# A change to a kernel

A Trainium2 kernel in raw Bass. Each change is traced through the code before it is run; then its result is given, and at the end why.

## The inputs

From the reference program:

~~~python
D_MODEL = 1024
BATCH = 1
SEQ = 1024
DEPTH = 1
HEAD_DIM = 64
BLK = 128
CONV_CH = D_MODEL // 4
CONV_K = 31
SWA_HEADS = 4
SWA_KV_HEADS = 2
SWA_WINDOW = 128
RET_HEADS = 4
RET_QK = 64
RET_V = 128
NSA_HEADS = 4
NSA_CMP_LEN = 32
NSA_CMP_STRIDE = 16
NSA_CMP_HIDDEN = 256
NSA_SLC_LEN = 64
NSA_TOPN = 8
NSA_WINDOW = 512
NSA_FORCE = 1e4
N_EXPERTS = 64
TOP_K = 6
N_GROUPS = 8
TOPK_GROUPS = 4
D_EXPERT = D_MODEL // 4
ROUTE_SCALE = 2.5
MOE_BLK = 128
N_BRANCH = 4
ALPHA = (2 * DEPTH) ** 0.25
BETA = (8 * DEPTH) ** -0.25
LN_EPS = 1e-5
NEG_INF = -1e30
IN_WIDTHS = (
    2 * CONV_CH,
    SWA_HEADS * HEAD_DIM, SWA_KV_HEADS * HEAD_DIM, SWA_KV_HEADS * HEAD_DIM,
    RET_HEADS * RET_QK, RET_HEADS * RET_QK, RET_HEADS * RET_V, RET_HEADS * RET_V,
    NSA_HEADS * HEAD_DIM,
    HEAD_DIM, HEAD_DIM, HEAD_DIM, HEAD_DIM, HEAD_DIM, HEAD_DIM,
    3 * NSA_HEADS,
    N_BRANCH * D_MODEL,
)
kernel_name = 'hybrid_conv_swa_retention_nsa_moe_deepnorm'
~~~

The reference program's inputs, by name, type and shape:

~~~text
x: float32 [1, 1024, 1024]
w_in: float32 [1, 1024, 7308]
conv_dw: float32 [1, 31, 256]
conv_db: float32 [1, 256]
conv_ln_g: float32 [1, 256]
conv_ln_b: float32 [1, 256]
swa_sink: float32 [1, 4]
ret_gn_g: float32 [1, 512]
ret_gn_b: float32 [1, 512]
nsa_pe_k: float32 [1, 32, 64]
nsa_w1_k: float32 [1, 2048, 256]
nsa_w2_k: float32 [1, 256, 64]
nsa_pe_v: float32 [1, 32, 64]
nsa_w1_v: float32 [1, 2048, 256]
nsa_w2_v: float32 [1, 256, 64]
p_conv: float32 [1, 256, 1024]
p_swa: float32 [1, 256, 1024]
p_ret: float32 [1, 512, 1024]
p_nsa: float32 [1, 256, 1024]
w_out: float32 [1, 1024, 1024]
ln1_g: float32 [1, 1024]
ln1_b: float32 [1, 1024]
router_w: float32 [1, 64, 1024]
router_b: float32 [1, 64]
moe_wg: float32 [1, 64, 1024, 256]
moe_wu: float32 [1, 64, 1024, 256]
moe_wd: float32 [1, 64, 256, 1024]
sh_wg: float32 [1, 1024, 256]
sh_wu: float32 [1, 1024, 256]
sh_wd: float32 [1, 256, 1024]
ln2_g: float32 [1, 1024]
ln2_b: float32 [1, 1024]
~~~

## The kernel

This version passes the check below. Parts that the changes do not touch are left out, as marked.

~~~python
from contextlib import ExitStack
import numpy as np
import concourse.bass as bass
from concourse import mybir
F32, F32R, I32 = mybir.dt.float32, mybir.dt.float32r, mybir.dt.int32
ALU, ACT, AX = mybir.AluOpType, mybir.ActivationFunctionType, mybir.AxisListType
P = 128
D = 1024
S = 1024
KD = D // P
NT = S // P
HALF = 512
# ... lines 13 to 16 left out
E, NG, TOPG, TOPK, FE = 64, 8, 4, 6, 256
# ... lines 18 to 29 left out
IN_NAMES = ['x', 'w_in', 'conv_dw', 'conv_db', 'conv_ln_g', 'conv_ln_b', 'swa_sink', 'ret_gn_g', 'ret_gn_b',
            'nsa_pe_k', 'nsa_w1_k', 'nsa_w2_k', 'nsa_pe_v', 'nsa_w1_v', 'nsa_w2_v', 'p_conv', 'p_swa', 'p_ret',
            'p_nsa', 'w_out', 'ln1_g', 'ln1_b', 'router_w', 'router_b', 'moe_wg', 'moe_wu', 'moe_wd',
            'sh_wg', 'sh_wu', 'sh_wd', 'ln2_g', 'ln2_b']
O_CONV, O_SQ, O_SK, O_SV, O_RQ, O_RK, O_RV, O_RG, O_NQ = 0, 512, 768, 896, 1024, 1280, 1536, 2048, 2560
O_KC, O_KS, O_VS, O_KW, O_VW, O_GT, O_MG = 2816, 2944, 3008, 3072, 3136, 3200, 3212
# ... lines 36 to 87 left out
def chunk_list():
# ... lines 89 to 96 left out
    gates = [('merge', (j, b), one(O_MG + b * D + j * P)) for j in range(KD) for b in range(4)]
    out += ret(0) + gates[:9] + ret(1)
    out += [('swa_q', c, pairs(O_SQ + c * 64, O_SQ + c * 64 + 128)) for c in range(2)]
    out += [('swa_k', 0, one(O_SK)), ('swa_v', 0, one(O_SV))]
    out += gates[9:12]
# ... lines 102 to 104 left out
    return out + gates[12:]
# ... lines 106 to 223 left out
        fill('vsvw', g)
    adv(1)
    fill('pe')
    adv(6)
    for l in range(0, CMP_LEN, HID_STEP):
        items.append(('hidden', l))
        adv(1)
    items.append(('hidden_t',))
    adv(1)
    items.append(('compress',))
    adv(1)
    for n in range(NT):
        items.append(('cmp_score', n))
        adv(3)
        fill('cmp', n)
    attention(NSA, (last - state['q']) / (len(NSA) - 2))
    adv(last)
    return items
SCHEDULE = schedule()
def bcast(ap, axis, n):
    ap = ap.unsqueeze(axis)
    shape = list(ap.shape)
    shape[axis] = n
    return ap.broadcast_to(shape)
class Order:
    def __init__(self, eng, sem):
        self.eng, self.sem, self.n = eng, sem, 0
    def after(self, ins):
# ... lines 252 to 258 stand in the diff
            return ctx.enter_context(nc.sbuf_tensor(name, shape, dt))
        cst = sb('a_const', [P, c_ap.shape[1]])
        def const(name):
            at, width = c_at[name]
            return cst[:, at:at + width]
        ident = const('ident')
        x_hi, x_lo = sb('x_hi', [P, KD, S], F32R), sb('x_lo', [P, KD, S], F32R)
        w_hi, w_lo = sb('w_hi', [P, 2, KD, P], F32R), sb('w_lo', [P, 2, KD, P], F32R)
        w_raw = sb('w_raw', [P, 2, KD, P])
        gate_out = sb('gate_out', [P, 2, HALF])
        reg_a_at = nc.sbuf_base
        reg_a, reg_b, reg_s = sb('reg_a', [P, 8 * 1024]), sb('reg_b', [P, 8 * 1024]), sb('reg_s', [P, 5 * 1024])
        state, o_stats = sb('state', [P, 2, P]), sb('o_stats', [P, 16, 6])
        o_mv, o_rstd = sb('o_mv', [P, 16, 2]), sb('o_rstd', [P, 16])
        hid = sb('hid', [P, 4, 64])
        k_cmp, v_cmp = sb('k_cmp', [P, 64]), sb('v_cmp', [64, DH])
        w2k, w2v = sb('w2k', [P, 2, P]), sb('w2v', [P, 2, DH])
        cs = sb('cs', [P, 2, 4, NCMP])
        c_max, c_sum = sb('c_max', [P, 4]), sb('c_sum', [P, 4])
        c_all = sb('c_all', [P, 65])
        imp, imp_top, imp_cut = sb('imp', [P, NSLC]), sb('imp_top', [P, 8]), sb('imp_cut', [P, NSLC])
        gate_n = sb('gate_n', [P, NT, 12])
        sel_pen = sb('sel_pen', [P, NT, NSLC])
        out_t = sb('out_t', [P, 2, 2, P])
        conv_n = sb('conv_n', [34, 256])
        conv_p = sb('conv_p', [P, 2, 34])
        pe_n, pe_t = sb('pe_n', [32, P]), sb('pe_t', [P, 32])
        sink8 = sb('sink8', [P, 4])
        m_raw, m_neg, den, e_sink = sb('m_raw', [P, SLOTS]), sb('m_neg', [P, SLOTS]), sb('den', [P, SLOTS]), sb('e_sink', [P, SLOTS])
# ... lines 288 to 298 left out
        x_nat = view(reg_a, 0, NT, D)
# ... lines 300 to 346 left out
        W = work_at
        work = [nc.alloc_sbuf_tensor_at(f'work{i}', [P, KD * S], F32, offset=W + 4 * KD * S * i)[:, :] for i in range(2)]
        merged, w_out = (w.rearrange('p (k s) -> p k s', k=KD) for w in work)
# ... lines 350 to 359 left out
        y_raw = lambda a, b, cols: w_out[:, a:b, cols] if b <= KD else merged[:, a - 2:b - 2, cols]
        PIECES = [(a, b, slice(h * HALF, (h + 1) * HALF)) for h in range(2) for a, b in SPLIT]
        p_hi_ready, p_lo_ready, y_hi_ready, y_lo_ready, b_order = (
            keep(n) for n in ('p_hi_ready', 'p_lo_ready', 'y_hi_ready', 'y_lo_ready', 'b_order'))
        p_lo_first = keep('p_lo_first')
        p_in, g_in = ([keep(f'{n}{i}') for i in range(2)] for n in ('p_in', 'g_in'))
# ... lines 366 to 385 left out
        X_PIECES = [(0, 0, 2), (0, 2, 4), (0, 4, 6), (0, 6, 8), (1, 0, 4), (1, 4, 8)]
        def raw_total(c):
            return sum(16 * len(CHUNKS[k][2]) for k in range(c % 2, c + 1, 2))
        @block.sync
        def _(sp):
            at, width = c_at['ident']
            sp.dma_start(ident, c_ap[:, at:at + width]).then_inc(ident_in, 16)
            def load(c):
                for dst, src, width in CHUNKS[c][2]:
                    sp.dma_start(w_raw[:, c % 2, :, dst:dst + width],
                                 d['w_in'][0, :, src:src + width].rearrange('(k p) n -> p k n', p=P)
                                 ).then_inc(w_in_s[c % 2], 16)
            def load_first(part):
                ks = slice(4 * part, 4 * part + 4)
                for dst, src, width in CHUNKS[0][2]:
                    sp.dma_start(w_raw[:, 0, ks, dst:dst + width],
                                 d['w_in'][0, 512 * part:512 * part + 512, src:src + width].rearrange(
                                     '(k p) n -> p k n', p=P)).then_inc(w_in_s[0] if part else w_first_in, 16)
            for i, (h, a, b) in enumerate(X_PIECES):
                sp.dma_start(x_nat[:, 4 * h:4 * h + 4, a * P:b * P],
                             d['x'][0, h * HALF:(h + 1) * HALF, a * P:b * P].rearrange('(n p) d -> p n d', p=P)
                             ).then_inc(x_in[i], 16)
                if i in (1, 3):
                    load_first(i // 2)
                if i == 5:
                    load(1)
            for c in range(2, NCH):
                if c == 2:
                    sp.dma_start(cst[:, width:], c_ap[:, width:]).then_inc(const_in, 16)
# ... lines 415 to 420 stand in the diff
                    sp.wait_ge(p_lo_first, 1)
                elif j > 2:
                    sp.wait_ge(p_lo_ready, j - 2)
                for (a, b), name in zip(SPLIT, ('p_conv', 'p_swa', 'p_ret', 'p_nsa')):
                    sp.dma_start(p_raw[j % 2][:, a:b, :], d[name][0, :, cols].rearrange('(c p) n -> p c n', p=P)
                                 ).then_inc(p_in[j % 2], 16)
            def gate(j, h):
                if j:
                    sp.wait_ge(half_merged, 2 * j + h - 1)
                sp.dma_start(g_sb[:, h, :, :], gates[j, :, :, h * HALF:(h + 1) * HALF].rearrange('b p s -> p b s')
                             ).then_inc(g_in[h], 16)
            def piece(i):
                a, b, cols = PIECES[i]
                sp.dma_start(y_raw(a, b, cols), yt[a:b, :, cols].rearrange('c p s -> p c s')).then_inc(piece_in[i], 16)
            sp.wait_ge(half_done, 2 * NCH)
            weights(0)
            sp.wait_ge(conv_stored, 16)
            piece(0)
            for i in range(2):
                sp.wait_ge(tile_stored[i], 16 * (NT + NT // 4))
            piece(1)
            sp.wait_ge(ret_stored, 32)
            piece(2)
            piece(3)
            for i in range(4, 7):
                piece(i)
            weights(1)
            sp.wait_ge(pv_done, ALL_PV)
# ... lines 449 to 455 left out
            for j in range(1, KD):
# ... lines 457 to 460 left out
                if 2 <= j < 6:
                    k = 2 * (j - 2)
                    sp.wait_ge(y_lo_ready, 8)
                    sp.dma_start(w_out[:, k:k + 2, :], d['w_out'][0, k * P:(k + 2) * P, :].rearrange('(k p) n -> p k n', p=P)
                                 ).then_inc(wo_in, 16)
        @block.gpsimd
        def _(pool):
# ... lines 468 to 476 left out
            pool.dma_start(sink8[:, :], d['swa_sink'].broadcast_to([P, 4])).then_inc(small_in, 16)
            pool.dma_start(gn_g[:, :, :], d['ret_gn_g'].broadcast_to([P, 512]).rearrange('p (a b) -> p a b', b=P)).then_inc(gn_in, 16)
            pool.dma_start(gn_b[:, :, :], d['ret_gn_b'].broadcast_to([P, 512]).rearrange('p (a b) -> p a b', b=P)).then_inc(gn_in, 16)
# ... lines 480 to 490 left out
            for item in SCHEDULE:
# ... lines 492 to 497 left out
                if item[0] == 'conv_out':
                    pool.wait_ge(conv_fin, 1)
                    pool.dma_start(yt[0:2].rearrange('c p s -> p c s'), conv_y).then_inc(conv_stored, 16)
                elif item[0] == 'ret_store':
                    pair = item[1]
                    pool.wait_ge(fill_out, 4 * pair + 4)
                    pool.dma_start(yt[4 + 2 * pair:6 + 2 * pair].rearrange('c p s -> p c s'),
                                   RET[pair]['out']).then_inc(ret_stored, 16)
                elif item[0] == 'out':
# ... lines 507 to 509 left out
                    if kind == 'swa':
                        for e in range(2):
                            pool.dma_start(yt[2 + e].rearrange('(c d) s -> d c s', c=2)[:, :, n * P:(n + 1) * P],
                                           out_t[64 * e:64 * e + 64, n % 2]).then_inc(tile_stored[n % 2], 16)
                    else:
                        pool.dma_start(yt[8:10, :, n * P:(n + 1) * P].rearrange('c p s -> p c s'),
# ... lines 516 to 531 left out
        def _(pe):
# ... lines 533 to 738 left out
            for j in range(KD):
# ... lines 740 to 742 left out
                for h in range(2):
                    if j:
                        pe.wait_ge(half_merged, 2 * j + h - 1)
                    for b, (lo, hi) in enumerate(SPLIT):
# ... lines 747 to 754 left out
                        ins.then_inc(y_done, 1)
        @block.scalar
        def _(act):
            order = Order(act, act_order)
            def half(c, h):
                kind, i, _ = CHUNKS[c]
                act.wait_ge(half_done, 2 * c + h + 1)
                if kind == 'merge':
# ... lines 763 to 767 left out
                    act.dma_start(gates[i[0], i[1], :, h * HALF:(h + 1) * HALF], gate_out[:, m % 2, :]
# ... lines 769 to 900 left out
            def p_high(j):
                act.wait_ge(p_in[j % 2], 64 * (j // 2 + 1))
                if j >= 2:
                    act.wait_ge(y_done, 8 * (j - 1))
                act.activation(p_hi[j % 2][:, :, :], p_raw[j % 2][:, :, :], ACT.Copy).then_inc(p_hi_ready, 1)
            for i, (a, b, cols) in enumerate(PIECES):
                if i == 0:
                    continue
                act.wait_ge(piece_in[i], 16)
# ... lines 910 to 915 left out
        def _(dve):
# ... lines 917 to 920 left out
            for item in SCHEDULE:
# ... lines 922 to 941 left out
                elif what == 'conv_h':
# ... lines 943 to 947 left out
                    for c in range(2):
                        body = conv_h[:, c, CONV_K - 1:]
                        order.after(dve.scalar_tensor_tensor(body, conv_gate[:, c, :], 1.0, body, ALU.add, ALU.mult))
                elif what == 'tap':
                    k = item[1]
                    for c in range(2):
                        if k == 0:
                            ins = dve.tensor_scalar(conv_y[:, c, :], conv_h[:, c, 0:S], conv_p[:, c, 0:1],
                                                    conv_p[:, c, 31:32], ALU.mult, ALU.add)
                        else:
                            dve.wait_ge(taps_done, 2 * k - 1 + c)
                            ins = dve.scalar_tensor_tensor(conv_y[:, c, :], conv_h[:, c, k:k + S], conv_p[:, c, k:k + 1],
                                                           conv_y[:, c, :], ALU.mult, ALU.add)
# ... lines 961 to 968 left out
                elif what == 'conv_var':
# ... lines 970 to 972 left out
                    for c in range(2):
                        ins = dve.tensor_scalar(conv_y[:, c, :], conv_y[:, c, :], conv_p[:, c, 32:33],
                                                conv_p[:, c, 33:34], ALU.mult, ALU.add)
                    ins.then_inc(conv_norm, 1)
                elif what == 'conv_out':
                    dve.wait_ge(conv_th, 1)
                    dve.wait_ge(conv_norm, 1)
                    dve.scalar_tensor_tensor(conv_y, conv_gate, 1.0, conv_y, ALU.add, ALU.mult).then_inc(conv_fin, 1)
# ... lines 981 to 995 left out
                elif what == 'ret_b':
# ... lines 997 to 1003 left out
                    else:
                        for e in range(2):
                            rows = slice(64 * e, 64 * e + 64)
                            dve.scalar_tensor_tensor(state[rows, e, :], state[rows, e, :],
                                                     const('chunk_decay')[rows, pair:pair + 1], kv[rows, :],
                                                     ALU.mult, ALU.add)
# ... lines 1010 to 1013 left out
                elif what == 'ret_norm':
# ... lines 1015 to 1032 left out
                    for table, op in ((gn_g, ALU.mult), (gn_b, ALU.add)):
# ... lines 1034 to 1038 left out
                    order.after(dve.scalar_tensor_tensor(R['g'], R['th'], 1.0, R['g'], ALU.add, ALU.mult))
                    dve.tensor_tensor(R['v'], R['v'], R['g'], ALU.mult).then_inc(ret_fin, 1)
                elif what == 'sel_table':
                    n = item[1]
                    order.after(dve.tensor_tensor(
                        dist_n[:, 0:(n + 1) * P].rearrange('p (b l) -> p b l', l=SLC),
                        const('dist_sel')[:, 896 - P * n:1024].rearrange('p (b l) -> p b l', l=SLC),
                        bcast(sel_pen[:, n, 0:2 * n + 2], 2, SLC), ALU.add))
                elif what == 'max':
# ... lines 1048 to 1058 left out
                    for at in range(0, L, HALF):
                        w = min(HALF, L - at)
                        ins = dve.scalar_tensor_tensor(soft[s][:, at:at + w], table[:, at:at + w], -8.0 * slope,
                                                       bank[2 + 2 * (u % 2) + at // HALF][:, 0:w], ALU.mult, ALU.add)
# ... lines 1063 to 1070 left out
                elif what == 'norm':
# ... lines 1072 to 1075 left out
                    if kind == 'swa':
                        order.after(dve.tensor_scalar(den[:, s:s + 1], den[:, s:s + 1], e_sink[:, s:s + 1], 1e-30,
                                                      ALU.add, ALU.max))
# ... lines 1079 to 1088 left out
                elif what == 'fill' and item[2] == 'pe':
                    dve.wait_ge(fill_out, item[1] + 1)
                    src = kcvc.rearrange('p (i l) -> p l i', l=CMP_STRIDE)
                    for part in range(2):
                        rows = slice(CMP_STRIDE * part, CMP_STRIDE * (part + 1))
                        dve.tensor_tensor(z_cmp[:, rows, 0:NCMP], src[:, :, part:part + NCMP],
                                          bcast(pe_t[:, rows], 2, NCMP), ALU.add).then_inc(z_ready, 1)
                elif what == 'cmp_score':
# ... lines 1097 to 1103 left out
                    for h in range(4):
                        B = bank[2 + 2 * (n % 2) + h % 2]
                        ins = dve.scalar_tensor_tensor(cs[:, n % 2, h, :], const('dist_cmp')[:, n * NCMP:(n + 1) * NCMP],
                                                       -8.0 * SLOPE_NSA[h], B[:, h * 64:h * 64 + NCMP], ALU.mult, ALU.add)
# ... lines 1108 to 1118 left out
                    order.after(dve.tensor_tensor(imp[:, :], imp[:, :],
                                                  c_all[:, 0:64].rearrange('p (j c) -> p j c', c=4)[:, :, 0], ALU.add))
                    order.after(dve.tensor_tensor(imp[:, :], imp[:, :], const('imp_keep')[:, n * NSLC:(n + 1) * NSLC],
                                                  ALU.mult))
                    order.after(dve.tensor_tensor(imp[:, :], imp[:, :], const('imp_set')[:, n * NSLC:(n + 1) * NSLC],
                                                  ALU.add))
# ... lines 1125 to 1131 left out
            dve.tensor_tensor(p_lo[0][:, :, :], p_raw[0][:, :, :], p_hi[0][:, :, :].bitcast(F32), ALU.subtract
                              ).then_inc(p_lo_first, 1)
            for i, (a, b, cols) in enumerate(PIECES):
                if i == 0:
                    dve.wait_ge(pv_done, TABLES_READ)
                    dve.wait_ge(piece_in[0], 16)
                    order.after(dve.tensor_copy(y_hi[0][:, a:b, :], y_raw(a, b, cols)))
                else:
                    dve.wait_ge(y_hi_ready, i)
                if i == 4:
                    dve.wait_ge(pv_done, ALL_PV)
                dve.tensor_tensor(y_lo[i // 4][:, a:b, :], y_raw(a, b, cols), y_hi[i // 4][:, a:b, :].bitcast(F32), ALU.subtract
                                  ).then_inc(y_lo_ready, 1)
            for j in range(KD):
                for h in range(2):
                    dve.wait_ge(g_in[h], 16 * (j + 1))
                    cols = slice(h * HALF, (h + 1) * HALF)
                    total = merged[:, j, cols]
                    for b in range(4):
                        dve.wait_ge(y_done, 8 * j + 4 * h + b + 1)
                        out = total if b == 0 else term[:, b % 2, :]
                        order.after(dve.scalar_tensor_tensor(out, g_sb[:, h, b, :], 1.0, bank[4 * h + b][:, :],
                                                             ALU.add, ALU.mult))
                        if b:
                            ins = dve.tensor_tensor(total, total, out, ALU.add)
                            if b < 3:
                                order.after(ins)
                    ins.then_inc(half_merged, 1)
        return work
# ... lines 1161 to 1167 stand in the diff
        x1_n = x1[:, 0:NT * D].rearrange('p (n d) -> p n d', d=D)
        x1_t = x1[:, NT * D + NU * D:2 * NT * D].rearrange('p (t k c) -> p t k c', t=NU, c=P)
        spare = x1[:, 2 * NT * D:2 * NT * D + 2048]
        scores = sb('scores', [P, NT, E])
        cst, rb = sb('e_const', [P, consts_moe.shape[1]]), sb('rb', [P, E])
        sh_at = (nc.sbuf_base + 31) // 32 * 32
        sh = sb('sh', [P, 6144])
        assert nc.sbuf_base == sh_at + 4 * 6144
        late_at = (nc.sbuf_base + 31) // 32 * 32
        x1_late = sb('x1_late', [P, NT - NU, KD, P])
        assert nc.sbuf_base == late_at + 4 * (NT - NU) * D
        turned_x1 = lambda t: x1_t[:, t, :, :] if t < NU else x1_late[:, t - NU, :, :]
        bank = [ctx.enter_context(nc.psum_tensor(f'e_bank{i}', [P, HALF], F32)) for i in range(8)]
        s_gu = sh[:, 0:4096].rearrange('p (k f) -> p k f', k=KD)
        s_d = sh[:, 4096:6144].rearrange('p (k n) -> p k n', k=2)
        def const(name):
            at, width = c_at[name]
            return cst[:, at:at + width]
        ident = const('ident')
        ident1 = sb('b_ident', [P, P])
        norm1 = sb('norm1', [P, 2 * D])
        g1, b1 = norm1[:, 0:D], norm1[:, D:2 * D]
        hidden, silu, u_sb = (norm1[:, 512 * i:512 * (i + 1)].rearrange('p (s f) -> p s f', s=2) for i in range(3))
        hid_t = [a.rearrange('p (j c) -> p j c', j=2) for a in (norm1[:, 1536:1792], work[:, 2048:2304])]
        n_blk, end_blk, le, ek = (norm1[:, 1792 + 64 * i:1792 + 64 * (i + 1)] for i in range(4))
        r_nat, r_t = x1_n[0:E, NT - 1, :], sb('r_t', [P, KD, E])
        eps = sb('b_eps', [P, 1])
        stats, mv, sd = sb('ln_stats', [P, 2, 2, 6]), sb('ln_mv', [P, 2, 2]), sb('ln_sd', [P, 2])
        w_gu = nc.alloc_sbuf_tensor_at('w_gu', [P, 4, 2, KD, FE], F32, offset=rings_at)
        w_d = nc.alloc_sbuf_tensor_at('w_d', [P, 4, 2, D], F32, offset=rings_at + 4 * 2 * KD * S)
        w4 = lambda i: work[:, 2048 * i:2048 * (i + 1)].rearrange('p (s c) -> p s c', s=2)
# ... lines 1199 to 1202 left out
        d_hi, d_lo, h_hi, h_lo = (nc.alloc_sbuf_tensor_at(name, [P, 2, n], F32R, offset=sh_at + at) for name, n, at in (
            ('d_hi', D, 0), ('d_lo', D, 8 * D), ('h_hi', P, 16 * D), ('h_lo', P, 16 * D + 8 * P)))
        d_hi, d_lo, h_hi, h_lo = d_hi[:, :, :], d_lo[:, :, :], h_hi[:, :, :], h_lo[:, :, :]
        work_at, spare_at = rings_at - 4 * KD * S, rings_at + 4 * (KD * S + 2 * NT * D)
        u_hi = [nc.alloc_sbuf_tensor_at(f'u_hi{j}', [P, 2, 2, FE], F32R, offset=work_at + 4 * (6 + j) * D) for j in range(2)]
        x_hi = nc.alloc_sbuf_tensor_at('x_g_hi', [P, 2, KD, P], F32R, offset=work_at + 4 * 2 * D)
        x_lo = nc.alloc_sbuf_tensor_at('x_g_lo', [P, 4, P], F32R, offset=sh_at + 16 * D + 16 * P)
        u_lo = [nc.alloc_sbuf_tensor_at(f'u_lo{j}', [P, 2, 2, FE], F32R, offset=at) for j, at in enumerate(
            (sh_at + 20 * D, spare_at))]
        x_gt = work[:, 2048:4096].rearrange('p (s k c) -> p s k c', s=2, c=P)
        wo_hi = nc.alloc_sbuf_tensor_at('wo_hi', [P, 4, D], F32R, offset=rings_at + 4 * 2 * KD * S)
        wo_lo = nc.alloc_sbuf_tensor_at('wo_lo', [P, 4, D], F32R, offset=rings_at + 4 * 4 * D)
        m_hi = nc.alloc_sbuf_tensor_at('m_hi', [P, 2, 4, P], F32R, offset=late_at + 4 * (NT - NU - 1) * D)
        m_lo = nc.alloc_sbuf_tensor_at('m_lo', [P, 4, S], F32R, offset=work_at + 4 * 4 * S)
        g2, b2 = (w_gu[:, 1, 1, 4 * i:4 * i + 4, :].rearrange('p k f -> p (k f)') for i in range(2))
        zero_at = (nc.sbuf_base + 31) // 32 * 32
        zero = sb('zero', [P, D])[:, :]
        assert nc.sbuf_base == zero_at + 4 * D
# ... lines 1221 to 1230 left out
        steps = work[:, 0:512].rearrange('p (e s) -> p e s', s=8)
# ... lines 1232 to 1234 left out
        table_f = work[0:1, 3072:3072 + 2 * MAXB]
        row_gate = sb('row_gate', [P, 2])
        idx, idx_out = sb('idx', [P, 2], I32), sb('idx_out', [P, 2], I32)
        rows2 = x1[:, NT * D:2 * NT * D].rearrange('p (n d) -> p n d', d=D)
# ... lines 1239 to 1241 left out
        odd_rows = x1_n[:, 0:2, :]
        e_in, s_gu_done = sem('early_in'), sem('s_gu_done')
        x_in = acc_row_in = piece_in
        ln_in, id_in = sem('ln_in'), sem('id_in')
        r_tr, r_ready, c_order, eps_set = sem('r_tr'), sem('r_ready'), sem('c_order'), sem('b_eps_set')
        mix_done, xa_ready, mv_done, sd_done, pre_read, x1_done = (sem('mix_done'), sem('xa_ready'), sem('mv_done'),
                                                                   sem('sd_done'), sem('pre_read'), sem('x1_done'))
        x1_tr, x1_t_out, router_done, x1_stored = sem('x1_tr'), sem('x1_t_out'), sem('router_done'), sem('x1_stored')
        scored, tail_in = sem('scored'), sem('tail_in')
        wo_hi_ready, wo_lo_ready, m_hi_ready, m_lo_ready = (
            sem(n) for n in ('wo_hi_ready', 'wo_lo_ready', 'm_hi_ready', 'm_lo_ready'))
        d_hi_ready, d_lo_ready, h_hi_ready = sem('d_hi_ready'), sem('d_lo_ready'), sem('h_hi_ready')
        zero_set, zero_in = sem('zero_set'), sem('zero_in')
        scattered = [sem('scattered0'), sem('scattered1')]
        odd_in = [sem(f'odd_in{t}') for t in range(NT)]
        words_ready, u_hi_ready, u_lo_dve = sem('words_ready'), sem('u_hi_ready'), sem('u_lo_dve')
        d_order, mask_done, counted, ek_done, tab_done, tab_ready, placed, slots_put, slots_in, slots_set, key_read = (
            sem('d_order'), sem('mask_done'), sem('counted'), sem('ek_done'), sem('tab_done'), sem('tab_ready'),
            sem('placed'), sem('slots_put'), sem('slots_in'), sem('slots_set'), sem('key_read'))
        s_silu, s_h, s_ht, s_ht_out, s_down, s_y, s_acc_ready = (
            sem(n) for n in ('s_silu', 's_h', 's_ht', 's_ht_out', 's_down', 's_y', 's_acc_ready'))
        acc_in = [sem('acc_in0'), sem('acc_in1')]
        x_scaled, acc_rest, last_done = sem('x_scaled'), sem('acc_rest'), sem('last_done')
        w_gu_in, w_d_in = ([sem(f'{n}{i}') for i in range(4)] for n in ('w_gu_in', 'w_d_in'))
        gathered = [sem('gathered0'), sem('gathered1')]
        gu_landed, d_landed, gu_blocks, d_blocks = sem('gu_landed'), sem('d_landed'), sem('gu_blocks'), sem('d_blocks')
        idx_ready, gate_ready, xt_done, xgt_ready, sg_ready, h_ready, ht_done, ht_ready, \
            y_act, gathers, so_ready = (
# ... lines 1270 to 1277 stand in the diff
        def trips(eng):
            eng.wait_ge(tab_ready, 1)
            return eng.value_load(table[0:1, 2 * MAXB:2 * MAXB + 1], min_val=1, max_val=MAXB // 2 - 4)
        def expert_of(eng, b):
            return eng.value_load(table[0:1, bass.ds(b, 1)], min_val=0, max_val=E - 1)
        def word_of(eng, c):
            return eng.value_load(words[0:1, bass.ds(c, 1)], min_val=0, max_val=2 ** 20 - 1)
        def up_weights(slot, j):
            return w_gu[:, bass.ds(slot, 1), :, PLAIN + 2 * j:PLAIN + 2 * j + 2, :].rearrange('p a m k f -> p (a m) (k f)')
        def up_part(u):
            return u.rearrange('p m k f -> p m (k f)')
        @block.sync
        def _(sp):
            def load_up(e, s):
                for m, name in enumerate(('moe_wg', 'moe_wu')):
                    sp.dma_start(w_gu[:, s, m, :, :].rearrange('p k f -> p (k f)'),
                                 d[name][0, bass.ds(e, 1)].rearrange('a (p k) f -> p (a k f)', k=KD)
                                 ).then_inc(w_gu_in[s], 16)
            def load_down(e, s):
                sp.dma_start(w_d[:, s, :, :].rearrange('p k f -> p (k f)'),
                             d['moe_wd'][0, bass.ds(e, 1)].rearrange('a (p k) f -> p (a k f)', k=2)
                             ).then_inc(w_d_in[s], 16)
            def up_landed(s, turn):
                sp.wait_ge(w_gu_in[s], 32 * turn + 32)
                sp.sem_inc(gu_landed, 1)
            def down_landed(s, turn):
                sp.wait_ge(w_d_in[s], 16 * turn + 16)
                sp.sem_inc(d_landed, 1)
# ... lines 1306 to 1320 left out
            sp.dma_start(g1, d['ln1_g'].broadcast_to([P, D])).then_inc(ln_in, 16)
            sp.dma_start(b1, d['ln1_b'].broadcast_to([P, D])).then_inc(ln_in, 16)
            sp.dma_start(cst[:, :], consts_moe).then_inc(e_in, 16)
            sp.dma_start(rb[:, :], d['router_b'].broadcast_to([P, E])).then_inc(e_in, 16)
# ... lines 1325 to 1332 left out
            for t in range(NT):
# ... lines 1334 to 1337 left out
                sp.dma_start(x1d[t * P:(t + 1) * P, :], x1_n[:, t, :]).then_inc(x1_stored, 16)
# ... lines 1339 to 1341 left out
            for t in range(NU, NT):
                sp.wait_ge(x_scaled, t - NU + 1)
                sp.dma_start(acc[t * P:(t + 1) * P, :], x1_n[:, t, :]).then_inc(acc_rest, 16)
            sp.wait_ge(acc_rest, 16 * (NT - NU))
            load_up(3, 3)
            for t in range(NU):
# ... lines 1348 to 1351 left out
                if t == 1:
                    sp.wait_ge(slots_put, 16 * NT * TOPK)
                    sp.dma_start(slots_sb[:, 0:NT * E, :].rearrange('p (j e) w -> p j (e w)', e=E),
                                 slots.rearrange('(j p e) w -> p j (e w)', j=NT, e=E)).then_inc(slots_in, 16)
                sp.wait_ge(s_acc_ready, t + 1)
                sp.dma_start(acc[t * P:(t + 1) * P, :], s_acc[:, t % 2, :]).then_inc(acc_in[t % 2], 16)
            up_landed(0, 0)
            up_landed(1, 0)
            down_landed(0, 0)
            sp.wait_ge(s_y, NU)
            for k in range(2):
                sp.wait_ge(gathered[k], 16)
            load_up(2, 2)
            n = trips(sp)
            step(1, 1, 0)
            step(2, 2, 0)
            step(3, 3, 0)
            with sp.Fori(1, E // 4 - 1) as i:
                for s in range(4):
                    step(4 * i + s, s, i)
            for k in range(E - 4, E):
                step(k, k % 4, k // 4)
                if k == E - 3:
                    sp.wait_ge(gu_blocks, blocks_until(E - 4) + 2)
                    for i, name in enumerate(('sh_wg', 'sh_wu')):
                        sp.dma_start(tail_gu[:, :, i * FE:(i + 1) * FE], d[name][0].rearrange('(k p) f -> p k f', p=P)
                                     ).then_inc(tail_in, 16)
                if k == E - 2:
                    sp.wait_ge(gu_blocks, blocks_until(E - 3) + 2)
                    sp.dma_start(tail_d, d['sh_wd'][0].rearrange('(k p) n -> p k n', p=P)).then_inc(tail_in, 16)
                    sp.dma_start(g2, d['ln2_g'].broadcast_to([P, D])).then_inc(ln_in2, 16)
                    sp.dma_start(b2, d['ln2_b'].broadcast_to([P, D])).then_inc(ln_in2, 16)
            sp.wait_ge(d_blocks, 2 * n + 4)
            sp.wait_ge(scattered[0], 16 * n + 32)
            for t in range(NT):
                sp.dma_start(rows2[:, t, :], acc[t * P:(t + 1) * P, :]).then_inc(acc_row_in[t], 16)
# ... lines 1388 to 1396 stand in the diff
                sp.dma_start(out[0, S - P:S, cols], rows2[:, NT - 1, cols]).then_inc(out_stored, 16)
            sp.wait_ge(out_stored, 16 * (NT + 1))
        @block.gpsimd
        def _(pool):
            def gather(s, blk):
                pool.wait_ge(idx_ready, blk + 1)
                if not isinstance(blk, int) or blk >= 2:
                    pool.wait_ge(xt_done, blk)
                pool.sem_inc(gathers, 1)
                pool.indirect_dma_start(out=x_g[:, s, :], out_offset=None, in_=x1d[:, :],
                                        in_offset=bass.IndirectOffsetOnAxis(ap=idx[:, s:s + 1], axis=0),
                                        bounds_check=S - 1, oob_is_err=False).then_inc(gathered[s], 16)
            def merged_low(t):
                pool.wait_ge(m_hi_ready, t + 1)
                cols = slice(t * P, (t + 1) * P)
                pool.tensor_tensor(m_lo[:, :, cols], merged[:, 4:8, cols], m_hi[:, t % 2, :, :].bitcast(F32), ALU.subtract
                                   ).then_inc(m_lo_ready, 1)
            pool.memset(zero, 0.0).then_inc(zero_set, 1)
            pool.memset(slots_sb[:, :, 0], 4 * S)
            pool.memset(slots_sb[:, :, 1], 0).then_inc(slots_set, 1)
            pool.wait_ge(zero_set, 1)
            pool.wait_ge(slots_set, 1)
            pool.dma_start(slots.rearrange('(p c) w -> p (c w)', p=P),
                           slots_sb[:, 0:NT * E, :].rearrange('p c w -> p (c w)')).then_inc(zero_in, 16)
            for t in range(2):
                merged_low(t)
            pool.wait_ge(mix_done, 1)
            pool.dma_start(x1d[S:S + P, :], zero).then_inc(zero_in, 16)
            pool.dma_start(acc[S:S + P, :], zero).then_inc(scattered[0], 16)
            pool.dma_start(acc_odd[S:S + P, :], zero).then_inc(scattered[1], 16)
            for t in range(NT):
                pool.dma_start(acc_odd[t * P:(t + 1) * P, :], zero).then_inc(zero_in, 16)
            def place_rows(n):
                pool.wait_ge(placed, n + 1)
                for i in range(TOPK):
                    pool.indirect_dma_start(out=slots[:, :],
# ... lines 1433 to 1446 left out
            gather(1, 3)
            for s in range(2):
                pool.wait_ge(acc_in[s], 16 * NU // 2)
            pool.wait_ge(acc_rest, 16 * (NT - NU))
            n = trips(pool)
            def body(b, s, i, ahead=True):
                if ahead:
                    gather(s, b + 4)
                pool.wait_ge(y_act, b + 2)
                pool.wait_ge(so_ready, b + 2)
                pool.wait_ge(scattered[s], 16 * i + 16)
                pool.sem_inc(gathers, 1)
                pool.indirect_dma_start(out=(acc, acc_odd)[s][:, :], out_offset=bass.IndirectOffsetOnAxis(ap=idx_out[:, s:s + 1], axis=0),
                                        in_=y_out[:, s, :], in_offset=None, bounds_check=S - 1, oob_is_err=False,
                                        compute_op=ALU.add
                                        ).then_inc(scattered[s], 16)
            with pool.Fori(0, n) as i:
                for s in range(2):
                    body(2 * i + s, s, i)
            for s in range(2):
                body(2 * n + s, s, n, ahead=False)
            pool.wait_ge(gathered[0], 16 * n + 32)
            pool.wait_ge(gathered[1], 16 * n + 32)
            pool.wait_ge(scattered[0], 16 * n + 32)
            pool.wait_ge(scattered[1], 16 * n + 32)
            pool.sem_inc(gathers, 1)
            for t in range(2, NT):
                pool.wait_ge(acc_row_in[t], 48)
# ... lines 1475 to 1484 stand in the diff
                pe.sem_inc(sm, v)
            def rows_out(t):
                if t >= 2:
                    pe.wait_ge(pre_read, t - 1)
                rows = slice(t * P, (t + 1) * P)
                for h in range(2):
                    for k in range(4):
                        pe.matmul(bank[2 * (t % 2) + h][:, :], merged[:, k, rows], w_out[:, k, h * HALF:(h + 1) * HALF],
                                  start=k == 0, stop=False)
                if t >= 4:
                    counts(t - 4)
                if t == 0:
                    pe.wait_ge(wo_lo_ready, 4)
                pe.wait_ge(m_lo_ready, t + 1)
                for h in range(2):
                    cols = slice(h * HALF, (h + 1) * HALF)
                    for k in range(4):
                        for i, (m, w) in enumerate(((m_hi[:, t % 2, k, :], wo_hi), (m_hi[:, t % 2, k, :], wo_lo),
                                                    (m_lo[:, k, rows], wo_hi))):
                            ins = pe.matmul(bank[2 * (t % 2) + h][:, :], m, w[:, k, cols], start=False,
                                            stop=k == 3 and i == 2)
                ins.then_inc(mix_done, 1)
            def shared_up(t, part=None):
                s = t % 2
                if t >= 2 and part != 1:
                    pe.wait_ge(s_silu, t - 1)
                for k in range(KD) if part is None else range(4 * part, 4 * part + 4):
                    ins = pe.matmul(bank[s][:, :], turned_x1(t)[:, k, :], (s_gu if t <= NU else tail_gu)[:, k, :], start=k == 0,
# ... lines 1513 to 1621 left out
            pe.wait_ge(half_merged, 2 * KD)
            pe.wait_ge(wo_in, 64)
# ... lines 1624 to 1703 left out
        def _(act):
# ... lines 1705 to 1734 left out
            def merged_high(t):
                if t >= 2:
                    act.wait_ge(mix_done, t - 1)
                act.activation(m_hi[:, t % 2, :, :], merged[:, 4:8, t * P:(t + 1) * P], ACT.Copy).then_inc(m_hi_ready, 1)
            act.wait_ge(half_merged, 2 * KD)
            act.wait_ge(wo_in, 64)
            merged_high(0)
            for k in range(4):
                act.activation(wo_hi[:, k, :], w_out[:, 4 + k, :], ACT.Copy).then_inc(wo_hi_ready, 1)
# ... lines 1744 to 1806 left out
            def body(b, s, i, ahead1=True, ahead=True):
# ... lines 1808 to 1826 left out
                act.activation(y_out[:, s, HALF:D], bank[3][:, :], ACT.Copy).then_inc(y_act, 1)
# ... lines 1828 to 1834 left out
            def deviation(a, b):
                act.wait_ge(mv_done2, b)
                act.activation(sd2[:, a:b], mv2[:, a:b, 1], ACT.Sqrt, bias=eps[:, 0:1]).then_inc(sd_done2, b - a)
            def normal(t, cols=slice(0, D)):
                act.wait_ge(centered, t + 1)
                act.wait_ge(rstd_ready, t + 1)
                act.activation(rows2[:, t, cols], rows2[:, t, cols], ACT.Identity, scale=rstd[:, t:t + 1],
# ... lines 1842 to 1866 left out
        def _(dve):
# ... lines 1868 to 1873 left out
            def normed1(t):
# ... lines 1875 to 1877 left out
                for h in range(2):
                    cols = slice(h * HALF, (h + 1) * HALF)
                    ins = dve.scalar_tensor_tensor(row[:, cols], bank[2 * s + h][:, :], 0.5, row[:, cols], ALU.mult, ALU.add)
# ... lines 1881 to 1890 left out
                dve.tensor_tensor(row, row, b1, ALU.add).then_inc(x1_done, 1)
            def chosen(n):
                dve.wait_ge(scored, n + 1)
                X(dve.tensor_tensor(biased, scores[:, n, :], rb[:, :], ALU.add))
# ... lines 1895 to 1898 left out
                X(dve.tensor_tensor(gs[:, 0:NG], t3[:, :, 0], t3[:, :, 1], ALU.add))
# ... lines 1900 to 1903 left out
                X(dve.tensor_tensor(cand[:, 0:E].rearrange('p (g h) -> p g h', g=NG),
                                    biased.rearrange('p (g h) -> p g h', g=NG), bcast(cut_g[:, 0:NG], 2, EG), ALU.add))
# ... lines 1906 to 1909 left out
                if n:
                    dve.tensor_tensor(run[:, n, :], run[:, n - 1, :], mask[:, n, :], ALU.add).then_inc(mask_done, 1)
# ... lines 1912 to 1914 left out
            def put(n):
                dve.wait_ge(counted, n + 1)
                dve.scalar_tensor_tensor(key, bank[7][:, n * E:(n + 1) * E], float(E), const('expert1'), ALU.mult, ALU.add
# ... lines 1918 to 1926 left out
                dve.tensor_scalar(place[:, n, :], key_top[:, 0:TOPK], -1.0, None, ALU.add)
                dve.tensor_scalar(entry[:, n, :, 1].bitcast(F32), gate6, g_sum, ROUTE, ALU.mult, ALU.mult).then_inc(placed, 1)
            dve.wait_ge(half_merged, 2 * KD)
            for k in range(4):
                dve.wait_ge(wo_hi_ready, k + 1)
                dve.tensor_tensor(wo_lo[:, k, :], w_out[:, 4 + k, :], wo_hi[:, k, :].bitcast(F32), ALU.subtract
# ... lines 1933 to 1949 left out
            def shared_sum(t):
                s = t % 2
                dve.wait_ge(s_y, t + 1)
                dve.tensor_tensor(s_acc[:, s, :], s_acc[:, s, :], s_row[:, s, :], ALU.add).then_inc(s_acc_ready, 1)
# ... lines 1954 to 1967 left out
            X(dve.tensor_tensor_scan(le[:, :], end_blk[:, :], n_blk[:, :], 0.0, ALU.mult, ALU.add))
# ... lines 1969 to 1978 left out
            dve.scalar_tensor_tensor(ek[:, 1:2], ek[:, 1:2], float(E), ek[:, 0:1], ALU.mult, ALU.add).then_inc(ek_done, 1)
# ... lines 1980 to 2036 left out
            dve.scalar_tensor_tensor(words[:, :], table_f[:, MAXB + 2:2 * MAXB], 1024.0, table_f[:, MAXB:MAXB + L], ALU.mult,
                                     ALU.add).then_inc(words_ready, 1)
# ... lines 2039 to 2075 left out
            def joined(t):
# ... lines 2077 to 2080 left out
                for h in range(2):
                    cols = slice(h * HALF, (h + 1) * HALF)
                    ins = dve.tensor_tensor(rows2[:, t, cols], rows2[:, t, cols], bank[4 - 2 * (t % 2) + h][:, :], ALU.add)
                ins.then_inc(s_y, 1)
                dve.wait_ge(s_y, t + 1)
            def statistics(t):
                s = t % 2
                dve.wait_ge(odd_in[t], 16)
                for h in range(2):
                    ins = dve.bn_stats(stats[:, s, h, :], rows2[:, t, h * HALF:(h + 1) * HALF])
                X(ins)
                dve.bn_aggr(mv2[:, t, :], stats[:, s, :, :]).then_inc(mv_done2, 1)
                dve.wait_ge(mv_done2, t + 1)
            def center(t):
                dve.scalar_tensor_tensor(rows2[:, t, :], rows2[:, t, :], mv2[:, t, 0:1], g2, ALU.subtract, ALU.mult
                                         ).then_inc(centered, 1)
            def inverse(a, b):
                dve.wait_ge(sd_done2, b)
                dve.reciprocal(rstd[:, a:b], sd2[:, a:b]).then_inc(rstd_ready, b - a)
            joined(4)
            for t in range(2):
                dve.wait_ge(acc_row_in[t], 48)
                dve.wait_ge(odd_in[t], 16)
                X(dve.tensor_tensor(rows2[:, t, :], rows2[:, t, :], odd_rows[:, t, :], ALU.add))
# ... lines 2105 to 2107 left out
            dve.wait_ge(ln_in2, 32)
# ... lines 2109 to 2116 left out
            inverse(2, 4)
            joined(5)
            statistics(5)
            center(4)
            center(5)
            inverse(4, 6)
            joined(6)
            statistics(6)
            center(6)
            joined(7)
            inverse(6, 7)
            statistics(7)
            center(7)
            inverse(7, 8)
            for h in range(2):
                cols = slice(h * HALF, (h + 1) * HALF)
                dve.wait_ge(scaled, NT + h)
                dve.tensor_tensor(rows2[:, NT - 1, cols], rows2[:, NT - 1, cols], b2[:, cols], ALU.add).then_inc(last_done, 1)
def program(nc, d, consts, c_at, consts_moe, e_at, out):
    yt = nc.dram_tensor('yt', (10, P, S), F32, kind='Internal').ap()
    gates = nc.dram_tensor('gates', (KD, 4, P, S), F32, kind='Internal').ap()
    x1d = nc.dram_tensor('x1d', (S + P, D), F32, kind='Internal').ap()
    acc, acc_odd = (nc.dram_tensor(k, (S + P, D), F32, kind='Internal').ap() for k in ('acc', 'acc_odd'))
    slots = nc.dram_tensor('slots', (S * E, 2), I32, kind='Internal').ap()
    with ExitStack() as ctx:
        def sem(name):
            return ctx.enter_context(nc.semaphore(name))
        d = dict(d, ident=consts_moe[:, e_at['ident'][0]:e_at['ident'][0] + P])
        used = []
# ... lines 2146 to 2153 stand in the diff
        merged, w_out = (w.rearrange('p (k s) -> p k s', k=KD) for w in work)
        assert nc.sbuf_base == rings_at + 4 * KD * S
# ... lines 2156 to 2162 stand in the diff
    nc = bacc.Bacc('TRN2', target_bir_lowering=False, num_devices=1)
    (c_tab, c_at), (e_tab, e_at) = packed(constants()), packed(constants_moe())
    arrays = {f'in_{k}': np.ascontiguousarray(inputs[k]) for k in IN_NAMES}
    arrays['in_tables'], arrays['in_tables_moe'] = c_tab, e_tab
    aps = {k: nc.dram_tensor(k, v.shape, mybir.dt.from_np(v.dtype), kind='ExternalInput').ap() for k, v in arrays.items()}
    out = nc.dram_tensor('out_0', (1, S, D), F32, kind='ExternalOutput').ap()
    program(nc, {k: aps[f'in_{k}'] for k in IN_NAMES}, aps['in_tables'], c_at, aps['in_tables_moe'], e_at, out)
    got = run_bass_kernel_spmd(nc, [arrays], core_ids=[0])
    return got.results[0]['out_0']
~~~

## The check

Each version is built for the chip and then run in the instruction-level simulator with its race detector on. The run must end, and the outputs must be finite and agree with the reference within bounds. A version can fail by a data race, a semaphore race, a deadlock, NaN or inf, wrong values, a read of memory that it has not written, or a refusal by the build. The simulator fills memory that was never written with NaN and refuses most reads of bytes that still belong to an earlier tile.

## Change 1, to the kernel above

~~~diff
--- before.py
+++ after.py
@@ -252,7 +252,7 @@
         self.n += 1
         ins.then_inc(self.sem, 1)
         self.eng.wait_ge(self.sem, self.n)
-def front(nc, d, c_ap, c_at, yt, gates, y_done, half_merged, wo_in, piece_in, sem, keep):
+def front(nc, d, c_ap, c_at, yt, gates, out, bias_out, y_done, half_merged, wo_in, piece_in, sem, keep):
     with ExitStack() as ctx:
         work_at = (nc.sbuf_base + 31) // 32 * 32
         def sb(name, shape, dt=F32):
@@ -415,6 +415,8 @@
                 sp.wait_ge(w_lo_ready, c - 1)
                 sp.wait_ge(w_hi_ready, c - 1)
                 load(c)
+                if 0 <= c - 20 < NT - 1:
+                    sp.dma_start(out[0, (c - 20) * P:(c - 19) * P, :], d['ln2_b'].broadcast_to([P, D])).then_inc(bias_out, 16)
             def weights(j):
                 cols = slice(j * P, (j + 1) * P)
                 if j == 2:
@@ -1161,7 +1163,7 @@
 CMP_FILL = next(item[1] for item in SCHEDULE if item[0] == 'fill' and item[2] == 'cmp')
 EARLY_LOADS = 16 * 5
 SPLIT = [(0, 2), (2, 4), (4, 8), (8, 10)]
-def back(nc, d, c_at, merged, w_out, work, rings_at, half_merged, wo_in, piece_in, consts_moe, x1d, acc, acc_odd, slots, x1, out, sem):
+def back(nc, d, c_at, merged, w_out, work, rings_at, half_merged, wo_in, piece_in, consts_moe, x1d, acc, acc_odd, slots, x1, out, bias_out, sem):
     with ExitStack() as ctx:
         def sb(name, shape, dt=F32):
             return ctx.enter_context(nc.sbuf_tensor(name, shape, dt))
@@ -1270,8 +1272,8 @@
                 sem(n) for n in ('idx_ready', 'gate_ready', 'xt_done', 'xgt_ready', 'sg_ready',
                                  'h_ready', 'ht_done', 'ht_ready', 'y_act', 'gathers', 'so_ready'))
         rstd_ready, centered, scaled, zero_bias = sem('rstd_ready'), sem('centered'), sem('scaled'), sem('zero_bias')
-        ln_in2, mv_done2, sd_done2, row_done, out_stored = (
-            sem(n) for n in ('ln_in2', 'mv_done2', 'sd_done2', 'row_done', 'out_stored'))
+        ln_in2, mv_done2, sd_done2, out_stored = (
+            sem(n) for n in ('ln_in2', 'mv_done2', 'sd_done2', 'out_stored'))
         block = ctx.enter_context(nc.Block())
         CREDIT = ((gu_blocks, 2), (d_blocks, 2), (h_ready, 2), (ht_done, 2), (y_act, 1), (xt_done, 1),
                   (ht_ready, 1), (so_ready, 1))
@@ -1388,9 +1390,6 @@
             sp.wait_ge(scattered[1], 16 * n + 32)
             for t in range(2):
                 sp.dma_start(odd_rows[:, t, :], acc_odd[t * P:(t + 1) * P, :]).then_inc(odd_in[t], 16)
-            for t in range(NT - 1):
-                sp.wait_ge(row_done, t + 1)
-                sp.dma_start(out[0, t * P:(t + 1) * P, :], rows2[:, t, :]).then_inc(out_stored, 16)
             for h in range(2):
                 cols = slice(h * HALF, (h + 1) * HALF)
                 sp.wait_ge(last_done, h + 1)
@@ -1475,10 +1474,10 @@
                 if t == NU:
                     pool.wait_ge(s_y, NU + 1)
                 pool.dma_start(out=rows2[:, t, :], in_=acc_odd[t * P:(t + 1) * P, :], accum_op=ALU.add).then_inc(odd_in[t], 16)
-            pool.wait_ge(ln_in2, 32)
+            pool.wait_ge(bias_out, 16 * (NT - 1))
             for t in range(NT - 1):
                 pool.wait_ge(scaled, t + 1)
-                pool.tensor_tensor(rows2[:, t, :], rows2[:, t, :], b2, ALU.add).then_inc(row_done, 1)
+                pool.dma_start(out=out[0, t * P:(t + 1) * P, :], in_=rows2[:, t, :], accum_op=ALU.add).then_inc(out_stored, 16)
         @block.tensor
         def _(pe):
             for sm, v in CREDIT:
@@ -2146,8 +2145,9 @@
         def sem_mixers(name):
             used.append(nc.alloc_semaphore(name=name))
             return used[-1]
+        bias_out = sem('bias_out')
         y_done, half_merged, wo_in, piece_in = sem('y_done'), sem('half_merged'), sem('wo_in'), [sem(f'piece_in{i}') for i in range(8)]
-        work = front(nc, d, consts, c_at, yt, gates, y_done, half_merged, wo_in, piece_in, sem_mixers, sem)
+        work = front(nc, d, consts, c_at, yt, gates, out, bias_out, y_done, half_merged, wo_in, piece_in, sem_mixers, sem)
         for i in range(2):
             rings_at = (nc.sbuf_base + 31) // 32 * 32
             ctx.enter_context(nc.sbuf_tensor(f'held{i}', [P, KD * S], F32))
@@ -2156,7 +2156,7 @@
         x1 = ctx.enter_context(nc.sbuf_tensor('x1', [P, 2 * KD * S + 2048], F32))
         nc.clear_and_free_semaphores(used)
         nc.all_engine_barrier()
-        back(nc, d, e_at, merged, w_out, work[0], rings_at, half_merged, wo_in, piece_in, consts_moe, x1d, acc, acc_odd, slots, x1, out, sem)
+        back(nc, d, e_at, merged, w_out, work[0], rings_at, half_merged, wo_in, piece_in, consts_moe, x1d, acc, acc_odd, slots, x1, out, bias_out, sem)
 def kernel(**inputs):
     import concourse.bacc as bacc
     from concourse.bass_utils import run_bass_kernel_spmd
~~~

### Trace

1. The diff, in order.
 - `front` signature: gains `out` and `bias_out`.
 - SP chunk loop in `front`: for c with `0 <= c - 20 < NT - 1`, one DRAM-to-DRAM DMA from broadcast `ln2_b` into `out` rows of block c-20, `bias_out` += 16.
 - `back` signature: gains `bias_out`.
 - Semaphores in `back`: `row_done` is dropped; the other four names stay.
 - SP tail in `back`: the loop that waited on `row_done` and stored blocks 0..6 is dropped.
 - Pool tail: `wait_ge(ln_in2, 32)` becomes `wait_ge(bias_out, 16 * (NT - 1))`; the `tensor_tensor` with `b2` becomes an accumulating DMA from `rows2` into `out`, `out_stored` += 16.
 - `program`: `bias_out = sem('bias_out')`, passed to both calls.

2. Signatures and names. The calls read `gates, out, bias_out, y_done, ...` and `x1, out, bias_out, sem`, in the order of the new parameter lists. `front` receives the `d` built as `dict(d, ident=...)`, so `d['ln2_b']` is there, from `IN_NAMES`. No printed line of `front` rebinds `out` in the scope that `@block.sync` closes over; the `out = total if ...` is local to the DVE function, and `out` in `chunk_list` belongs to another function. Left-out lines of `front` cannot be checked for a rebinding.

3. Does the SP loop reach all seven blocks? It runs `for c in range(2, NCH)`. The merge gates alone give KD * 4 = 32 chunks, and the conv, retention and swa chunks come on top, so NCH exceeds 32. c = 20 writes out[0, 0:128], c = 23 writes out[0, 384:512], c = 26 writes out[0, 768:896]; c = 27 gives 7, which is not below 7. The DMAs number seven and `bias_out` ends at 112. The pool waits for 16 * 7 = 112. The count agrees.

4. Is the bias DMA legal? The destination is [128, 1024] fp32 in DRAM, the source `d['ln2_b'].broadcast_to([P, D])`, the same expression that loads `b2`. No cast and no accumulate, so SP may issue it. The destination names each element once, and a repeated source is allowed. With 128 as the outer size on both sides the work spreads over 16 engines, eight rows of 4 KiB each, far under 65,535 descriptors.

5. Does `bias_out` survive between the phases? `nc.clear_and_free_semaphores(used)` clears the list filled by `sem_mixers`. `bias_out` comes from `sem`, entered in the outer `ctx`, so it is neither cleared nor reused. The bias DMAs touch only DRAM, so the SBUF freed at the end of `front` does not concern them even if one is still in flight at the barrier.

6. Does an accumulate meet its bias write? The Trainium skill's DMA page warns that an accumulate reads its destination and writes later with nothing holding the bytes, and that the ordering available is the earlier DMA's full completion count. Here the pool waits for 112, which is every increment `bias_out` ever gets, so no partial count from several DMAs in flight can meet it early. Only after that is the first accumulate issued. All seven blocks are then written. Closed by `pool.wait_ge(bias_out, 16 * (NT - 1))`.

7. Do the accumulates collide with each other or with the last block? Block t covers rows 128t..128t+127, t = 0..6, all disjoint. SP writes only `out[0, S - P:S, cols]`, rows 896..1023, which neither the bias nor the accumulates touch. No overlapping pair in `out` is left unordered.

8. Is `rows2[:, t, :]` final when the DMA reads it? The pool does `wait_ge(scaled, t + 1)` for each t. The DVE work on the row (`joined`, the odd-row add, `center`) precedes ACT's `normal`, which waits `centered` and `rstd_ready` at t + 1 and rewrites the row in place. The line that increments `scaled` is left out, but the count t + 1 was the one that admitted the old Pool add to the same row; that add read and wrote the row, so it was the stricter access. The DVE's `wait_ge(scaled, NT + h)` for the last block agrees with one increment per row 0..6 and two for row 7: 8 after half 0, 9 after half 1. Does anything overwrite rows 0..6 afterwards? The last DVE lines write only `rows2[:, NT - 1, cols]`. The slow read by DMA is safe.

9. Is the accumulating DMA legal? Accumulate during DMA is for GpSimd only by the skill, and this is on the pool queue. Both sides are fp32, so there is no cast. The source is SBUF with the partitions on dim 0 and one contiguous 4 KiB row each; the destination is DRAM, [128, 1024]. The kernel's indirect scatters already add from SBUF into DRAM, and `accum_op=ALU.add` is already a plain `dma_start` argument. The row of 1024 elements is under the 2048-element limit of the compute unit. No bound is broken.

10. Removed waits. `ln_in2` guarded the pool's read of `b2`; the pool no longer reads `b2`. The remaining reader, the DVE's last add, is behind `dve.wait_ge(ln_in2, 32)` in the same stream. `row_done` had its increment in the pool and its wait in SP, and both are removed. No other printed line names it.

11. Final wait. `out_stored` gets 7 * 16 = 112 from the pool's DMAs and 2 * 16 = 32 from SP's two halves: 144. SP waits 16 * (NT + 1) = 144. Could a different set of increments meet it? 144 is the sum of all of them, so only completion of every store does. Mixing a pool queue and an SP queue on one semaphore leaves the total unique. The Trainium skill does not say that such a mixture is refused.

12. Deadlock? SP goes from the odd-row loads to `last_done`, which depends on DVE and ACT through `scaled`; neither waits in a printed line for a store to `out`. The pool's `bias_out` needs only SP's `front` loop, long past. No cycle forms. The semaphore count in `back` is unchanged (one out, one in), and `front` has one more.

13. Values. The old result for rows 0..6 was the scaled row plus `b2`; the new one is `ln2_b` plus the scaled row, the same single fp32 add. Row block 7 keeps the DVE add of `b2` and has no bias pre-written, so the bias is not counted twice.

14. Weighing. No fault was found. The riskiest new access is the read-modify-write of `out` after plain writes made in the earlier phase by another queue; it is closed by the wait for the full 112 on a semaphore that is not cleared between the phases. What remains is unseen lines and a possible builder check on a semaphore raised from two DMA queues. The forecast is a pass.

Verdict before the run: it passes the check (chance of passing: 87 in 100).

### Result

The version failed with a semaphore race.

~~~text
SemaphoreRace: SP (I-10306) increments semaphore 219:out_stored from 112 to 128 and is not ordered after Pool (I-13571)'s wait for it >= 112, which can be met by Pool (I-10630) (incremented it to 16), Pool (I-10632) (incremented it to 32), Pool (I-10634) (incremented it to 48), Pool (I-10636) (incremented it to 64), Pool (I-10638) (incremented it to 80), Pool (I-10640) (incremented it to 96), Pool (I-10642) (incremented it to 112) and also by Pool (I-10632) (incremented it to 32), Pool (I-10634) (incremented it to 48), Pool (I-10636) (incremented it to 64), Pool (I-10638) (incremented it to 80), Pool (I-10640) (incremented it to 96), Pool (I-10642) (incremented it to 112) and this update: on hardware the wait may pass after either.
~~~

## Trying a fix

The message names a Pool wait, I-13571, for `out_stored` >= 112. No printed line writes it; its number lies well past the Pool DMAs, so it is likely added after the last Pool line to collect that queue's own work. Those DMAs, I-10630 to I-10642, raise the count from 16 to 112, 7 * 16. The change put them on the semaphore of SP's two half stores. SP's I-10306 waits for `last_done`, not for the accumulates, so its 16 can replace that of I-10630 and meet the wait early. Step 11 weighed only SP's wait for 144. A repair must give the Pool's wait a count that SP cannot raise. A separate semaphore does so without holding SP's halves behind the accumulates. `bias_out` is raised in SP alone on printed lines.

~~~diff
--- before.py
+++ after.py
@@ -1273,6 +1273,6 @@
                                  'h_ready', 'ht_done', 'ht_ready', 'y_act', 'gathers', 'so_ready'))
         rstd_ready, centered, scaled, zero_bias = sem('rstd_ready'), sem('centered'), sem('scaled'), sem('zero_bias')
-        ln_in2, mv_done2, sd_done2, out_stored = (
-            sem(n) for n in ('ln_in2', 'mv_done2', 'sd_done2', 'out_stored'))
+        ln_in2, mv_done2, sd_done2, row_done, out_stored = (
+            sem(n) for n in ('ln_in2', 'mv_done2', 'sd_done2', 'row_done', 'out_stored'))
         block = ctx.enter_context(nc.Block())
         CREDIT = ((gu_blocks, 2), (d_blocks, 2), (h_ready, 2), (ht_done, 2), (y_act, 1), (xt_done, 1),
@@ -1395,5 +1395,6 @@
                 sp.wait_ge(last_done, h + 1)
                 sp.dma_start(out[0, S - P:S, cols], rows2[:, NT - 1, cols]).then_inc(out_stored, 16)
-            sp.wait_ge(out_stored, 16 * (NT + 1))
+            sp.wait_ge(out_stored, 32)
+            sp.wait_ge(row_done, 16 * (NT - 1))
         @block.gpsimd
         def _(pool):
@@ -1478,5 +1479,5 @@
             for t in range(NT - 1):
                 pool.wait_ge(scaled, t + 1)
-                pool.dma_start(out=out[0, t * P:(t + 1) * P, :], in_=rows2[:, t, :], accum_op=ALU.add).then_inc(out_stored, 16)
+                pool.dma_start(out=out[0, t * P:(t + 1) * P, :], in_=rows2[:, t, :], accum_op=ALU.add).then_inc(row_done, 16)
         @block.tensor
         def _(pe):
~~~

The seven accumulates alone raise `row_done`, to 112, and the two half stores alone raise `out_stored`, to 32. Every wait at the end then asks for the whole of its count, so no other set of increments can meet it. The final SP waits still cover all stores. One more semaphore is needed; `out_stored` had number 219 of 256, which leaves likely room. A data race or wrong value hidden behind the first message remains possible, but the bias wait orders the accumulates. Chance of passing: 88 in 100.

The patched version passed the check.

The run confirms that separate counts remove the race; it does not show where the Pool wait comes from, which the try gives as likely, and the patched version was not run on a chip. The patch cures the fault: Pool's share and SP's share can no longer fill each other's wait, and no order between the stores is added. It keeps the whole change and costs one semaphore.

## Why change 1 failed

The rule that decides the case: an increment that a wait for at least a count did not count is safe when it is ordered after that wait, or after the increments that the wait counted. SP's half stores were ordered after neither. The Trainium skill's DMA page gives the physical ground: two DMAs in flight on one semaphore can fill each other's count. Before the change, SP alone raised `out_stored`.

On a chip the Pool wait could pass early, but SP's wait for 144 still covers every store to `out`. What follows the Pool wait is not printed, so harm is unclear.

The trace in hindsight. Step 11 stopped too early, at a sentence that is true of the grand total alone: "Mixing a pool queue and an SP queue on one semaphore leaves the total unique." The sums 112, 32 and 144 are right, but the total was tested only for SP's printed wait, on the assumption that nothing waits for one queue's share. The step's closing remark also passes over the DMA page's advice of one semaphore per in-flight slot.

The printed code showed the hazard's form: two queues raise one semaphore, and nothing orders SP's stores against Pool's DMAs into `out`. A wait for either share alone is then open to the other.

Step 12 looked for cycles and counted semaphores, and so did not see this. Step 14 named "a possible builder check on a semaphore raised from two DMA queues" as a remainder but gave it little weight. The count of 112 for `bias_out` in step 3 holds.

To carry over. When a change moves some DMAs to another engine but keeps their completion semaphore, a semaphore race is possible where each engine's share can be waited for alone and the other engine's increments are ordered neither after that wait nor after the increments that it counts; a separate semaphore for each engine's share removes it. A final wait for the grand total does not make a shared semaphore safe for a wait on a part of it.
